# Start-up and first SSD group of block 0: constant loads, normalisation of the input, and the gate projection of the second group taken from un-normalised activations

A Trainium2 kernel in Tile, reviewed for correctness before it was run.

## The reference

~~~python
import math
import jax, jax.numpy as jnp
from jax import lax
import numpy as np
D_MODEL = 1024
BATCH = 1
SEQ = 2048
DEPTH = 1
N_META = 16
D_SSD = D_MODEL
SSD_HEAD_DIM = 64
SSD_HEADS = D_SSD // SSD_HEAD_DIM
SSD_GROUPS = 4
SSD_STATE = 128
SSD_CONV_K = 4
SSD_CHUNK = 128
SSD_CONV_DIM = D_SSD + 2 * SSD_GROUPS * SSD_STATE
GLA_HEADS = 4
GLA_DK = D_MODEL // 2
GLA_DV = D_MODEL
GLA_HEAD_K = GLA_DK // GLA_HEADS
GLA_HEAD_V = GLA_DV // GLA_HEADS
GLA_GATE_RANK = 16
GLA_GATE_TEMP = 16.0
GLA_CHUNK = 64
N_BRANCH = 2
D_BRANCH = D_MODEL
IN_WIDTHS = (
    D_SSD,
    SSD_CONV_DIM,
    SSD_HEADS,
    GLA_DK,
    GLA_DK,
    GLA_DV,
    GLA_DV,
    GLA_GATE_RANK,
    N_BRANCH * D_MODEL,
)
N_IN = sum(IN_WIDTHS)
EPS = 1e-6
kernel_name = "hybrid_ssd_gla_gated_merge"
def rmsnorm(x, w):
    xf = x.astype(jnp.float32)
    y = xf * lax.rsqrt(jnp.mean(xf * xf, axis=-1, keepdims=True) + EPS)
    return (y * w).astype(x.dtype)
def split_cols(t, widths):
    out, start = [], 0
    for w in widths:
        out.append(t[..., start:start + w])
        start += w
    return out
def causal_depthwise_conv(x, w, b):
    k = w.shape[0]
    out = lax.conv_general_dilated(
        x, w[:, None, :].astype(x.dtype), window_strides=(1,), padding=[(k - 1, 0)],
        dimension_numbers=('NWC', 'WIO', 'NWC'), feature_group_count=x.shape[-1])
    return out + b
def ssd_chunked(x, dt, a, bmat, cmat, chunk, state0):
    b, l, h, p = x.shape
    n = bmat.shape[-1]
    nc = l // chunk
    xc = x.reshape(b, nc, chunk, h, p)
    bc = bmat.reshape(b, nc, chunk, h, n)
    cc = cmat.reshape(b, nc, chunk, h, n)
    dtc = dt.reshape(b, nc, chunk, h)
    da = (dt * a.astype(jnp.float32)).reshape(b, nc, chunk, h).transpose(0, 3, 1, 2)
    da_cum = jnp.cumsum(da, axis=-1)
    causal = jnp.tril(jnp.ones((chunk, chunk), dtype=bool))
    seg = da_cum[..., :, None] - da_cum[..., None, :]
    decay = jnp.exp(jnp.where(causal, seg, -jnp.inf))
    scores = jnp.einsum('bzthn,bzshn->bhzts', cc, bc)
    y_diag = jnp.einsum('bhzts,bzsh,bzshp->bzthp', scores * decay, dtc, xc)
    decay_to_end = jnp.exp(da_cum[..., -1:] - da_cum)
    states = jnp.einsum('bzshn,bhzs,bzsh,bzshp->bzhpn', bc, decay_to_end, dtc, xc)
    chunk_decay = jnp.exp(da_cum[..., -1])
    def step(s, inp):
        st, dec = inp
        return dec[..., None, None] * s + st, s
    final, prev = lax.scan(step, state0,
                           (states.transpose(1, 0, 2, 3, 4), chunk_decay.transpose(2, 0, 1)))
    prev = prev.transpose(1, 0, 2, 3, 4)
    y_off = jnp.einsum('bzthn,bzhpn,bhzt->bzthp', cc, prev, jnp.exp(da_cum))
    return (y_diag + y_off).reshape(b, l, h, p), final
def gla_chunked(q, k, v, log_a, chunk, state0):
    b, l, h, dk = q.shape
    nc = l // chunk
    def to_chunks(t):
        return t.reshape(b, nc, chunk, h, t.shape[-1]).transpose(1, 0, 3, 2, 4)
    qc, kc, vc = to_chunks(q), to_chunks(k), to_chunks(v)
    gc = jnp.cumsum(to_chunks(log_a).astype(jnp.float32), axis=3)
    causal = jnp.tril(jnp.ones((chunk, chunk), dtype=bool))[:, :, None]
    def step(s, inp):
        qi, ki, vi, gi = inp
        o_inter = jnp.einsum('bhtk,bhkv->bhtv', qi * jnp.exp(gi), s)
        rel = gi[:, :, :, None, :] - gi[:, :, None, :, :]
        rel = jnp.exp(jnp.where(causal, rel, -jnp.inf))
        att = jnp.einsum('bhtk,bhsk,bhtsk->bhts', qi, ki, rel)
        o_intra = jnp.einsum('bhts,bhsv->bhtv', att, vi)
        g_last = gi[:, :, -1]
        k_dec = ki * jnp.exp(g_last[:, :, None, :] - gi)
        s_new = jnp.exp(g_last)[..., None] * s + jnp.einsum('bhsk,bhsv->bhkv', k_dec, vi)
        return s_new, o_inter + o_intra
    final, o = lax.scan(step, state0, (qc, kc, vc, gc))
    return o.transpose(1, 0, 3, 2, 4).reshape(b, l, h, vc.shape[-1]), final
def hybrid_layer(hres, norm_w, w_in, conv_w, conv_b, dt_bias, a_log, d_skip, ssd_norm_w,
                 gla_gate_w2, gla_gate_b, gla_norm_w, w_branch, w_out):
    b, l, _ = hres.shape
    m = N_META
    u = rmsnorm(hres, norm_w)
    proj = jnp.einsum('bld,dn->bln', u, w_in)
    z, xbc, dt_raw, q, k, v, g_gla, a_lr, merge_g = split_cols(proj, IN_WIDTHS)
    xbc = jax.nn.silu(causal_depthwise_conv(xbc, conv_w, conv_b))
    xs, bm, cm = split_cols(xbc, (D_SSD, SSD_GROUPS * SSD_STATE, SSD_GROUPS * SSD_STATE))
    xs = xs.reshape(b, l, SSD_HEADS, SSD_HEAD_DIM)
    rep = SSD_HEADS // SSD_GROUPS
    bm = jnp.repeat(bm.reshape(b, l, SSD_GROUPS, SSD_STATE), rep, axis=2)
    cm = jnp.repeat(cm.reshape(b, l, SSD_GROUPS, SSD_STATE), rep, axis=2)
    dt = jax.nn.softplus((dt_raw + dt_bias).astype(jnp.float32))
    a = -jnp.exp(a_log.astype(jnp.float32))
    s0 = jnp.zeros((b, SSD_HEADS, SSD_HEAD_DIM, SSD_STATE), jnp.float32)
    y_m, s_m = ssd_chunked(xs[:, :m], dt[:, :m], a, bm[:, :m], cm[:, :m], N_META, s0)
    y_r, _ = ssd_chunked(xs[:, m:], dt[:, m:], a, bm[:, m:], cm[:, m:], SSD_CHUNK, s_m)
    y = jnp.concatenate([y_m, y_r], axis=1) + d_skip[:, None] * xs
    y = y.reshape(b, l, D_SSD) * jax.nn.silu(z)
    y_ssd = rmsnorm(y.reshape(b, l, SSD_GROUPS, D_SSD // SSD_GROUPS),
                    ssd_norm_w.reshape(SSD_GROUPS, -1)).reshape(b, l, D_SSD)
    q = q.reshape(b, l, GLA_HEADS, GLA_HEAD_K) * (GLA_HEAD_K ** -0.5)
    k = k.reshape(b, l, GLA_HEADS, GLA_HEAD_K)
    v = v.reshape(b, l, GLA_HEADS, GLA_HEAD_V)
    gate_logit = jnp.einsum('blr,rk->blk', a_lr, gla_gate_w2) + gla_gate_b
    log_a = (jax.nn.log_sigmoid(gate_logit.astype(jnp.float32)) / GLA_GATE_TEMP)
    log_a = log_a.reshape(b, l, GLA_HEADS, GLA_HEAD_K)
    st0 = jnp.zeros((b, GLA_HEADS, GLA_HEAD_K, GLA_HEAD_V), jnp.float32)
    o_m, st_m = gla_chunked(q[:, :m], k[:, :m], v[:, :m], log_a[:, :m], N_META, st0)
    o_r, _ = gla_chunked(q[:, m:], k[:, m:], v[:, m:], log_a[:, m:], GLA_CHUNK, st_m)
    o = rmsnorm(jnp.concatenate([o_m, o_r], axis=1), gla_norm_w)
    y_gla = o.reshape(b, l, GLA_DV) * jax.nn.silu(g_gla)
    branches = jnp.stack([y_ssd.astype(y_gla.dtype), y_gla], axis=2)
    branch_proj = jnp.einsum('blnc,ncd->blnd', branches, w_branch)
    gates = jax.nn.sigmoid(merge_g.reshape(b, l, N_BRANCH, D_MODEL))
    merged = jnp.sum(gates * branch_proj, axis=2)
    return hres + jnp.einsum('bld,de->ble', merged, w_out)
def setup_inputs(seed: int = 0) -> dict:
    key = jax.random.key(seed)
    ks = jax.random.split(key, 16)
    f32 = jnp.float32
    nrm = jax.random.normal
    x = nrm(ks[0], (BATCH, SEQ, D_MODEL), f32)
    meta_tokens = nrm(ks[1], (N_META, D_MODEL), f32)
    norm_w = 1.0 + 0.02 * nrm(ks[2], (DEPTH, D_MODEL), f32)
    w_in = nrm(ks[3], (DEPTH, D_MODEL, N_IN), f32) * D_MODEL ** -0.5
    conv_w = nrm(ks[4], (DEPTH, SSD_CONV_K, SSD_CONV_DIM), f32) * SSD_CONV_K ** -0.5
    conv_b = 0.02 * nrm(ks[5], (DEPTH, SSD_CONV_DIM), f32)
    dt_init = jnp.exp(jax.random.uniform(ks[6], (DEPTH, SSD_HEADS), f32,
                                         minval=math.log(1e-3), maxval=math.log(1e-1)))
    dt_bias = dt_init + jnp.log(-jnp.expm1(-dt_init))
    a_log = jnp.log(jax.random.uniform(ks[7], (DEPTH, SSD_HEADS), f32, minval=1.0, maxval=16.0))
    d_skip = 1.0 + 0.1 * nrm(ks[8], (DEPTH, SSD_HEADS), f32)
    ssd_norm_w = 1.0 + 0.02 * nrm(ks[9], (DEPTH, D_SSD), f32)
    gla_gate_w2 = nrm(ks[10], (DEPTH, GLA_GATE_RANK, GLA_DK), f32) * GLA_GATE_RANK ** -0.5
    gla_gate_b = 0.5 * nrm(ks[11], (DEPTH, GLA_DK), f32)
    gla_norm_w = 1.0 + 0.02 * nrm(ks[12], (DEPTH, GLA_HEAD_V), f32)
    w_branch = nrm(ks[13], (DEPTH, N_BRANCH, D_BRANCH, D_MODEL), f32) * D_BRANCH ** -0.5
    w_out = nrm(ks[14], (DEPTH, D_MODEL, D_MODEL), f32) * D_MODEL ** -0.5
    final_norm_w = 1.0 + 0.02 * nrm(ks[15], (D_MODEL,), f32)
    return {"x": x, "meta_tokens": meta_tokens, "norm_w": norm_w, "w_in": w_in,
            "conv_w": conv_w, "conv_b": conv_b, "dt_bias": dt_bias, "a_log": a_log,
            "d_skip": d_skip, "ssd_norm_w": ssd_norm_w, "gla_gate_w2": gla_gate_w2,
            "gla_gate_b": gla_gate_b, "gla_norm_w": gla_norm_w, "w_branch": w_branch,
            "w_out": w_out, "final_norm_w": final_norm_w}
def reference(x, meta_tokens, norm_w, w_in, conv_w, conv_b, dt_bias, a_log, d_skip, ssd_norm_w,
              gla_gate_w2, gla_gate_b, gla_norm_w, w_branch, w_out, final_norm_w):
    b = x.shape[0]
    meta = jnp.broadcast_to(meta_tokens.astype(x.dtype)[None], (b, N_META, D_MODEL))
    h = jnp.concatenate([meta, x], axis=1)
    for i in range(DEPTH):
        h = hybrid_layer(h, norm_w[i], w_in[i], conv_w[i], conv_b[i], dt_bias[i], a_log[i],
                         d_skip[i], ssd_norm_w[i], gla_gate_w2[i], gla_gate_b[i], gla_norm_w[i],
                         w_branch[i], w_out[i])
    return rmsnorm(h, final_norm_w)[:, N_META:]
_drawn_inputs = setup_inputs
def setup_inputs(seed=0):
    import zlib
    import numpy as np
    out = dict(_drawn_inputs(seed))
    spreads = {}
    factors = {'norm_w': 3.013,
     'conv_b': 19.448,
     'ssd_norm_w': 200.0,
     'gla_norm_w': 106.192,
     'final_norm_w': 23.433,
     'd_skip': 62.073}
    for name, (base, spread) in spreads.items():
        noise = np.random.default_rng([zlib.crc32(name.encode()), seed]).standard_normal(out[name].shape)
        drawn = base * np.exp(spread * noise) if base else spread * noise
        out[name] = __import__('jax').numpy.asarray(drawn.astype(out[name].dtype))
    for name, factor in factors.items():
        out[name] = (out[name] * factor).astype(out[name].dtype)
    return out
~~~

## The kernel before

This version passed the check below.

Parts that the change does not touch are left out, as marked.

~~~python
from contextlib import ExitStack, nullcontext
import concourse.bass as bass
import concourse.tile as tile
from concourse import mybir
from concourse._compat import with_exitstack
F32 = mybir.dt.float32
F32R = mybir.dt.float32r
BF16 = mybir.dt.bfloat16
U8 = mybir.dt.uint8
AF = mybir.ActivationFunctionType
ALU = mybir.AluOpType
P = 128
D = 1024
KT = 8
META = 16
BLK = 512
NCH = BLK // P
SG = 4
GH = 4
NH = 16
EPS = 1e-6
NWR = 4
NSQ = 5
NT4 = 5
NACT = 8
NC1 = 6
SPINS = 14
LEVELS = (64, 32, 16, 8, 4, 2)
NMSK = len(LEVELS) + 1
QSCALE = 128.0 ** -0.5
ITEMP = 1.0 / 16.0
T_SSD = 0
T_GLA = 16
T_GATE = 32
@with_exitstack
def trunk_kernel(ctx: ExitStack, tc: tile.TileContext, xm, xmt, w_feat, w_tok, w_zm, w_br, w_o,
                 cf32, cmsk, pvec, fnw, hvec, gw2, out):
    nc = tc.nc
    seq = xm.shape[0] - META
    nblk = seq // BLK
    cnt = [0]
    def mk(pool, shape, dt, tag, bufs=None, **kw):
        cnt[0] += 1
        if bufs is not None:
            kw["bufs"] = bufs
        return pool.tile(shape, dt, tag=tag, name=f"{tag}_{cnt[0]}", **kw)
    base = ctx.enter_context(tc.tile_pool(name="base", bufs=1))
    wdram = ctx.enter_context(tc.tile_pool(name="wdram", bufs=1, space=bass.MemoryType.DRAM))
    dpool = ctx.enter_context(tc.tile_pool(name="dpool", bufs=2, space=bass.MemoryType.DRAM))
    mhalf = base.tile([P, 4], F32, name="mhalf")
    cst = base.tile([P, 4, P], F32, name="cst")
    hgw = base.tile([P, 2], F32, name="hgw")
    end_ot = base.tile([P, NCH, 256], F32, name="end_ot")
    end_gs = [base.tile([P, BLK], F32, name=f"end_g{j}") for j in range(2)]
    nc.vector.memset(mhalf, -0.5)
    def left(name):
        return wdram.tile([P, BLK], F32, tag=name, name=name, bufs=1)
    u_left = [[left(f"u_{b}_{kt}") for kt in range(KT)] for b in range(nblk)]
    y_left = [[[left(f"y{n}_{b}_{kt}") for kt in range(KT)] for b in range(nblk)] for n in range(2)]
    HB = BLK // 2
    UNIT = 2 * BLK
    nsb = seq // UNIT
    def make_sums(pool, tag, nb, braw, sums, j, c, store):
        cs = slice(c * HB, (c + 1) * HB)
        pair = [mk(pool, [P, 512], F32, tag, bufs=nb).rearrange("p (i c) -> p i c", i=2) for _ in range(2)]
        for r, (k, t) in zip((t[:, i] for t in pair for i in range(2)), ((0, 1), (0, 0), (1, 1), (1, 0))):
            nc.sync.dma_start(r, braw(4 * k + j, t)[:, cs])
        yield
        (b12, b11), (b22, b21) = [(t[:, 0], t[:, 1]) for t in pair]
        for o, x, y in ((b11, b12, b11), (b12, b22, b12), (b22, b22, b11), (b21, b21, b22)):
            (nc.vector if store is None else nc.gpsimd).tensor_tensor(o, x, y, op=ALU.subtract)
        if store is None:
            for dst, src in zip(sums, pair):
                late_store(dst[j][:, :, cs], src, 2)
            return
        yield
        yield
        for dst, src in zip(sums, pair):
            store.dma_start(dst[j][:, :, cs], src)
    stores, step_no = {}, [0]
    def late_store(dst, src, lag=1):
        stores.setdefault(step_no[0] + lag, []).append((dst, src))
    def new_sums(name):
        return [[wdram.tile([P, 2, BLK], F32, tag=f"{name}_t{i}_{j}", name=f"{name}_t{i}_{j}", bufs=1)
                 for j in range(4)] for i in range(2)]
    def braw_u(s):
        return lambda k, t: u_left[2 * s + t][k]
    def braw_y(n, s):
        return lambda k, t: y_left[n][2 * s + t][k]
# ... lines 90 to 104 left out
    outer = ctx.enter_context(tc.tile_pool(name="outer", bufs=1))
    first = ExitStack()
    early = first.enter_context(tc.tile_pool(name="early", bufs=2))
    upools = [outer, first.enter_context(tc.tile_pool(name="upool1", bufs=1))]
    wpool = first.enter_context(tc.tile_pool(name="wpool", bufs=3))
    bpool = first.enter_context(tc.tile_pool(name="bpool", bufs=1))
    wk = first.enter_context(tc.tile_pool(name="wk", bufs=2))
    sm = first.enter_context(tc.tile_pool(name="sm", bufs=4))
    const = first.enter_context(tc.tile_pool(name="const", bufs=1))
    pj = first.enter_context(tc.tile_pool(name="pj", bufs=3, space=bass.MemoryType.PSUM))
    pt = first.enter_context(tc.tile_pool(name="pt", bufs=3, space=bass.MemoryType.PSUM))
    pc = first.enter_context(tc.tile_pool(name="pc", bufs=2, space=bass.MemoryType.PSUM))
    def bank(pool, tag):
        return mk(pool, [P, 512], F32, tag)
    ident = cst[:, 0, :]
    tri = cst[:, 1, :]
    tris = cst[:, 2:4, :]
    pv = const.tile([P, 118], F32, name="pv")
    norm_w = pv[:, 0:8]
# ... lines 124 to 129 left out
    ones_r = const.tile([P, P], F32R, name="ones_r")
    ones = ones_r.bitcast(F32)
    ones_t = mk(wk, [P, P], F32, "bt")
    nc.vector.memset(ones_t, 1.0)
    nc.scalar.activation(ones_r, ones_t, AF.Copy)
    spin_bank = mk(pc, [P, 512], F32, "pc")
    def spin(n):
        for _ in range(n):
            nc.tensor.matmul(spin_bank[:, :P], ones_t, ones_t, start=True, stop=True)
    s_ssd = const.tile([P, SG, 256], F32, name="s_ssd")
    s_gla = const.tile([P, GH, 256], F32, name="s_gla")
    tails = const.tile([P, 16, 3], F32, name="tails")
    nc.vector.memset(tails, 0.0)
    kept, unsaved, early_w = {}, [], {}
    def load_w(key, src, low=None, staging=None):
        if key in early_w:
            return early_w.pop(key)
        n = src.shape[-1]
        raw = None if key in kept else mk(*staging or (early, [P, 512], F32, "wr", NWR))[:, :n]
        hl = mk(wpool, [P, 2, 512], F32R, "whl", bufs=4)[:, :, :n]
        if raw is None:
            nc.sync.dma_start(hl.bitcast(F32), kept[key])
        else:
            if low is None:
                save(2)
            nc.sync.dma_start(raw, src)
            if u_stores and len(kept) > 2:
                nc.sync.dma_start(*u_stores.pop(0))
            def parts(eng=nc.gpsimd):
                nc.scalar.activation(hl[:, 0], raw, AF.Copy)
                eng.tensor_tensor(hl[:, 1], raw, hl[:, 0].bitcast(F32), op=ALU.subtract)
                unsaved.append((kept[key], hl.bitcast(F32)))
            kept[key] = wdram.tile([P, 2, n], F32, tag="k_" + key, name="k_" + key, bufs=1)
            if low is None:
                parts()
            else:
                low.append(parts)
        return hl[:, 0], hl[:, 1]
    def save(n):
        while len(unsaved) > n:
            nc.sync.dma_start(*unsaved.pop(0))
    def accum(ps, stat, mov, first, last, **kw):
        (sh, sl), (mh, ml) = stat, mov
        nc.tensor.matmul(ps, sh, mh, start=first, stop=False, **kw)
        nc.tensor.matmul(ps, sh, ml, start=False, stop=False, **kw)
        nc.tensor.matmul(ps, sl, mh, start=False, stop=last, **kw)
    def proj_feat(key, src, segs, moving, halves=range(2), pss=None):
        pss = pss or [bank(pj, "pj") for _ in segs]
        for half in halves:
            h, lo = load_w(f"{key}_{half}", src[:, half * 512:(half + 1) * 512])
            for k4 in range(4):
                kt = half * 4 + k4
                cs = slice(k4 * P, (k4 + 1) * P)
                for ps, (a, n) in zip(pss, segs):
                    accum(ps[:, :n], (h[:, cs], lo[:, cs]), moving(kt, a, n), kt == 0, kt == KT - 1)
        return pss
    def proj_tok(key, src, u, starts, banks, width=256, per=2, both=None):
        nq = KT // per
        opened = set()
        for q0 in range(0, nq, 2):
            if q0 == nq // 2:
                yield
            ws = [load_w(f"{key}_{q}", src[:, q * per * width:(q + 1) * per * width]) for q in (q0, q0 + 1)]
            for i, ((bk, ps), a) in enumerate(zip(banks, starts)):
                for k2 in range(2 * per):
                    kt = q0 * per + k2
                    h, lo = ws[k2 // per]
                    cs = slice(k2 % per * width, (k2 % per + 1) * width)
                    if both is not None and i >= NCH:
                        for part in (h, lo):
                            nc.tensor.matmul(ps[:2 * META], both[:, kt], part[:, cs], start=kt == 0 and part is h,
                                             stop=kt == KT - 1 and part is lo)
                        continue
                    accum(ps[:, :width], tuple(t[:, kt, a:a + P] for t in u),
                          (h[:, cs], lo[:, cs]), bk not in opened, kt == KT - 1, skip_group_check=True)
                    opened.add(bk)
    def halves_of(pool, tag):
        bks = [bank(pool, tag) for _ in range(2)]
        return bks, [(i // 2, bks[i // 2][:, i % 2 * 256:(i % 2 + 1) * 256]) for i in range(4)]
    def rstd_of(ssq, n, scale):
# ... lines 210 to 212 left out
        return r
    def split(h, lo, src):
        nc.scalar.activation(h, src, AF.Copy)
        nc.vector.tensor_tensor(lo, src, h.bitcast(F32), op=ALU.subtract)
    u_stores = []
    u_pools_taken = []
    def u_pair(tt):
        pair = mk(upools[len(u_pools_taken) % 2], [P, 2, KT * (META + BLK)], F32R, "u")[:, :, :KT * tt]
        u_pools_taken.append(tt)
        return [pair[:, i].rearrange("p (k t) -> p k t", k=KT) for i in range(2)]
    def scale_u(kt, xk, rbc):
        nc.vector.scalar_tensor_tensor(xk, xk, norm_w[:, kt:kt + 1], rbc, op0=ALU.mult, op1=ALU.mult)
    def to_u(b, kt, xk, uh, ul):
        m0 = 0 if b else META
        nc.scalar.activation(uh[:, kt, :m0 + BLK], xk, AF.Copy)
        if b:
            nc.scalar.dma_start(u_left[b][kt], xk[:, m0:])
        else:
            u_stores.append((u_left[b][kt], xk[:, m0:]))
        nc.vector.tensor_tensor(ul[:, kt, :m0 + BLK], xk, uh[:, kt, :m0 + BLK].bitcast(F32), op=ALU.subtract)
    msk = const.tile([P, NMSK, P], U8, name="msk")
    hv = const.tile([P, 2, NH], F32, name="hv")
    hcw = const.tile([P, 16, 4], F32, name="hcw")
    hcb = const.tile([P, 16], F32, name="hcb")
    hsw = const.tile([P, 8], F32, name="hsw")
    nega = const.tile([P, NH], F32, name="nega")
    w2 = const.tile([48, 512], F32R, name="w2")
    def const_loads():
        nc.sync.dma_start(hv, hvec)
        w2r = mk(early, [P, META + BLK], F32, "acc", bufs=4)[:48, :512]
        for i in range(3):
            nc.sync.dma_start(w2r[16 * i:16 * i + 16, :], gw2)
        nc.sync.dma_start(cst[:, 2:], cf32[:, 2:])
        mstg = mk(wk, [P, D], F32, "tok4", bufs=NT4)[:, :NMSK * P]
        nc.sync.dma_start(mstg, cmsk)
        return w2r, mstg
    def first_consts(w2r, mstg):
        nc.vector.tensor_scalar(hcw, conv_w, 0.5, None, op0=ALU.mult)
        nc.vector.tensor_scalar(hcb, conv_b, 0.5, None, op0=ALU.mult)
# ... lines 252 to 254 left out
        nc.vector.tensor_scalar(nega, nega, -1.0, None, op0=ALU.mult)
        nc.scalar.activation(w2, w2r, AF.Copy)
        nc.vector.tensor_tensor(w2[32:48], w2r[32:48], w2[32:48].bitcast(F32), op=ALU.subtract)
        nc.vector.tensor_copy(msk.rearrange("p l t -> p (l t)"), mstg)
    def first_u():
        tt = META + BLK
        uh, ul = u_pair(tt)
        pair = mk(upools[1], [P, 2, KT * (META + BLK)], F32R, "u")
        xh, xl = [pair[:, i].rearrange("p (k t) -> p k t", k=KT) for i in range(2)]
        xs = [mk(wk, [P, META + BLK], F32, "act", bufs=NACT) for _ in range(KT)]
        zw, parts = {}, []
        def fetch_x(kt):
            (nc.scalar if kt in (1, 3) else nc.sync).dma_start(xs[kt], xmt[:, kt, :tt])
        def fetch_w(kt):
            zw[kt] = load_w(f"zm_{kt}", w_zm[:, kt * 288:(kt + 1) * 288], parts, kt > 3 and (wk, [P, BLK], F32, "sq", NSQ))
        nc.scalar.dma_start(pv, pvec)
        for kt in range(KT):
            fetch_x(kt)
            if kt < 4:
                fetch_w(kt)
        sq = [mk(wk, [P, 2, META + BLK], F32, "tok4", bufs=NT4) for _ in range(KT // 2)]
        total = [sq[0][:, 0], sq[2][:, 0]]
        def part_x(kt):
            nc.scalar.activation(xh[:, kt], xs[kt], AF.Identity, scale=norm_w[:, kt:kt + 1])
            nc.vector.scalar_tensor_tensor(xl[:, kt], xs[kt], norm_w[:, kt:kt + 1], xh[:, kt].bitcast(F32),
                                           op0=ALU.mult, op1=ALU.subtract)
        def square(kt, eng):
            dst = sq[kt // 2][:, kt % 2]
            if eng is nc.scalar:
                eng.activation(dst, xs[kt], AF.Square)
            else:
                eng.tensor_tensor(dst, xs[kt], xs[kt], op=ALU.mult)
        def add_square(kt):
            t = total[kt // 4]
            nc.vector.tensor_tensor(t, t, sq[kt // 2][:, kt % 2], op=ALU.add)
        banks = [bank(*pl) for pl in [(pj, "pj")] * 3 + [(pc, "pc")] * 2]
        at = [META + c * P for c in range(NCH)] + [0]
        n = len(at)
        def zm(kt, rows=range(n)):
            h, lo = zw[kt]
            for i in rows:
                c0 = 256 if i == NCH else 0
                accum(banks[i][:, c0:288], tuple(t[:, kt, at[i]:at[i] + P] for t in (xh, xl)),
                      (h[:, c0:288], lo[:, c0:288]), kt == 0, kt == KT - 1)
        ps = bank(pt, "pt")
        def tokens(j):
            for i, a in enumerate(at):
                nc.tensor.matmul(ps[:, 2 * i:2 * i + 2], total[j][:, a:a + P], ones[:, :2],
                                 start=j == 0 and i == 0, stop=j == 1, skip_group_check=True)
        spin(SPINS)
        V, S, G = nc.vector, nc.scalar, nc.gpsimd
        for kt in range(4):
            part_x(kt)
            parts[kt](V)
            if kt:
                square(kt - 1, S)
            if kt > 1:
                add_square(kt - 1)
            zm(kt)
        for kt in range(4, KT):
            fetch_w(kt)
        save(0)
        for kt in range(4, KT):
            square(kt - 1, S)
            part_x(kt)
            parts[kt](V)
            if kt != 5:
                add_square(kt - 1)
            if kt < 6:
                zm(kt)
            if kt == 4:
                tokens(0)
        square(KT - 1, S)
        add_square(KT - 1)
        tokens(1)
        low = []
        for key in ("s0_0", "s0_1", "s1_0", "s1_1"):
            t0, half = int(key[1]), int(key[3])
            early_w[key] = load_w(key, w_feat[T_SSD + t0][:, half * 512:(half + 1) * 512], low)
        nc.sync.dma_start(cst[:, :2], cf32[:, :2])
        staged = const_loads()
        save(0)
        r = mk(sm, [P, n], F32, "rs5", bufs=1)
        nc.vector.tensor_scalar(r, ps[:, :2 * n].rearrange("p (i two) -> p i two", two=2)[:, :, 0], 1.0 / D, EPS,
                                op0=ALU.mult, op1=ALU.add)
        nc.gpsimd.tensor_tensor(r, r, mhalf[:, 0:1].to_broadcast([P, n]), op=ALU.pow)
        low[0](G)
        low[1](G)
        first_consts(*staged)
        zm(6)
        rb, rm = bank(pt, "pt"), bank(pt, "pt")
        for c in range(NCH):
            nc.tensor.matmul(rb[:, c * P:(c + 1) * P], r[:, c:c + 1].to_broadcast([P, P]), ident,
                             start=True, stop=True)
        nc.tensor.matmul(rm[:, :META], r[:META, NCH:].to_broadcast([META, P]), ident[:META, :META],
                         start=True, stop=True)
        zm(7)
        rbc = s_gla.rearrange("p h c -> p (h c)")[:, :tt]
        nc.scalar.activation(rbc[:, META:], rb, AF.Copy)
        nc.scalar.activation(rbc[:, :META], rm[:, :META], AF.Copy)
        zt = [mk(wk, [P, 3, 288], F32, "tok4", bufs=NT4) for _ in range(2)]
        zr = [zt[i // 3][:, i % 3] for i in range(n)]
        for i in range(n):
            c0 = 256 if i == NCH else 0
            nc.scalar.activation(zr[i][:, c0:], banks[i][:, c0:288], AF.Identity, scale=r[:, i:i + 1])
        def scale(kt):
            scale_u(kt, xs[kt], rbc)
        def parts_u(kt):
            to_u(0, kt, xs[kt], uh, ul)
        def moving(kt, a, n):
            return tuple(t[:, kt, a:a + n] for t in (xh, xl))
        return (uh, ul), zr, moving, rbc, scale, parts_u, low[2:]
    def load_u(b):
        row0 = META + b * BLK
        uh, ul = u_pair(BLK)
        def fetch(src):
            xt = mk(early, [P, META + BLK], F32, "acc", bufs=4)[:, :BLK]
            nc.sync.dma_start(xt, src)
            return xt
        def fetch_rows(c):
            r0 = row0 + c * P
            return [fetch(xm[r0:r0 + P, i * BLK:(i + 1) * BLK]) for i in range(2)]
        def rows_rstd(xts, n):
            ss = mk(sm, [P, 1], F32, "ss")
            s2 = mk(sm, [P, 2], F32, "ss2")
            for i, xt in enumerate(xts):
                nc.scalar.activation(xt, xt, AF.Square, accum_out=s2[:, i:i + 1])
            nc.vector.tensor_tensor(ss, s2[:, 0:1], s2[:, 1:2], op=ALU.add)
            r = mk(sm, [P, 1], F32, "rs1")
            nc.vector.tensor_scalar(r[:n], ss[:n], 1.0 / D, EPS, op0=ALU.mult, op1=ALU.add)
            nc.gpsimd.tensor_tensor(r[:n], r[:n], mhalf[:n, 0:1], op=ALU.pow)
            return r
        rs = []
        rows = fetch_rows(0)
        yield
        for c in range(NCH):
            got, rows = rows, fetch_rows(c + 1) if c + 1 < NCH else None
            rs.append(rows_rstd(got, P))
            yield
        rb = bank(pt, "pt")
        for c in range(NCH):
            nc.tensor.matmul(rb[:, c * P:(c + 1) * P], rs[c].to_broadcast([P, P]), ident, start=True, stop=True)
        rbc = mk(early, [P, 3 + META + BLK], F32, "cin")[:, :BLK]
        nc.scalar.activation(rbc, rb, AF.Copy)
        cols = [fetch(xmt[:, kt, row0:row0 + BLK]) for kt in range(2)]
        yield
        for kt in range(KT):
            if kt + 2 < KT:
                cols.append(fetch(xmt[:, kt + 2, row0:row0 + BLK]))
            xk = cols[kt]
            scale_u(kt, xk, rbc)
            to_u(b, kt, xk, uh, ul)
            yield
        return uh, ul
    next_u = {}
    def fetch_u(b):
        next_u[b] = yield from load_u(b)
    class Block:
        pass
# ... lines 414 to 432 left out
    def dt_chain(o, psd):
# ... lines 434 to 437 left out
        def low_rank():
            for i in range(nck):
                nc.scalar.activation(
                    o.alr[:, i].rearrange("p (r c) -> p r c", c=16),
                    psd[i][:, 272:288].unsqueeze(1).to_broadcast([P, 3, 16]), AF.Copy)
        x = t80("dx")
        for i in range(nck):
# ... lines 445 to 460 left out
        nc.vector.tensor_tensor(ln, ln, e, op=ALU.subtract)
        dt = tkd[:, :nck]
        nc.vector.scalar_tensor_tensor(dt, x, 0.0, ln, op0=ALU.max, op1=ALU.add)
        nc.vector.tensor_tensor(x, dt, nega.unsqueeze(1).to_broadcast([P, nck, NH]), op=ALU.mult)
        yield
        ps = bank(pt, "pt")
# ... lines 467 to 481 left out
        if m0:
            nc.scalar.activation(ecu[:, :nck], tkc[:, :nck], AF.Exp)
            yield
        nc.vector.tensor_tensor(wde[:, :nck], wde[:, :nck], dt, op=ALU.mult)
        if not m0:
            nc.scalar.activation(ecu[:, :nck], tkc[:, :nck], AF.Exp)
# ... lines 488 to 492 left out
        if m0:
            yield
        nc.scalar.activation(cr, ps[:NH], AF.Copy)
        nc.scalar.dma_start(o.cumd, cr)
    def gates(o):
        m0, tt, chunks, g_all = o.m0, o.tt, o.chunks, o.g_all
        ast = mk(wk, [P, META + BLK], F32R, "act", bufs=NACT)[:48, :tt]
        for a, n in ([(0, META), (m0, BLK)] if m0 else [(0, BLK)]):
            ps = bank(pt, "pt")
            for i, (ca, cn) in enumerate(chunks):
                if a <= ca < a + n:
                    nc.tensor.transpose(ps[:48, ca - a:ca - a + cn], o.alr[:cn, i], ident[:cn, :cn])
            nc.scalar.activation(ast[:, a:a + n], ps[:48, :n], AF.Copy)
            nc.vector.tensor_tensor(ast[:32, a:a + n], ps[:32, :n], ast[:32, a:a + n].bitcast(F32),
                                    op=ALU.subtract)
            nc.scalar.activation(ast[:16, a:a + n], ps[:16, :n], AF.Copy)
        yield
        for h2 in range(0, GH, 2):
# ... lines 511 to 516 left out
                    nc.tensor.matmul(ps[:, :n], w2[:, h * P:(h + 1) * P], ast[:, a:a + n],
                                     start=True, stop=True)
                    nc.vector.tensor_scalar(gm[:, a:a + n], ps[:, :n], gb, 0.0, op0=ALU.add, op1=ALU.min)
                    nc.scalar.activation(g_all[:, h, a:a + n], ps[:, :n], AF.Abs, bias=gb)
            ga = g_all[:, h2:h2 + 2, :tt]
            nc.scalar.activation(ga, ga, AF.Exp, scale=-1.0)
            nc.scalar.activation(ga, ga, AF.Ln, bias=1.0)
            yield
            for h in (h2, h2 + 1):
                nc.vector.tensor_tensor(gmt[:, h % 2, :tt], gmt[:, h % 2, :tt], g_all[:, h, :tt], op=ALU.subtract)
                for a, n in chunks:
                    nc.vector.tensor_tensor_scan(g_all[:, h, a:a + n], ones[:, :n], gmt[:, h % 2, a:a + n], 0.0,
                                                 op0=ALU.mult, op1=ALU.add)
                yield
    def ssd_proj(o, g):
        m0, tt = o.m0, o.tt
        feats = []
        zs = mk(wk, [P, NCH, 256], F32, "tok4", bufs=NT4)
        if g == 0:
            pss = [bank(*pl) for pl in [(pj, "pj")] * 3 + [(pt, "pt")]]
            yield from proj_tok("zm", w_zm, o.u, o.starts, list(enumerate(pss)), 288, 1)
            begin(dt_chain(o, pss))
            done = [(ps[:, :256], zs[:, c]) for c, ps in enumerate(pss[:NCH])]
        else:
            if m0 and g == 1:
                o.both = mk(early, [P, KT, 2 * META], F32R, "both", bufs=1)
                nc.scalar.activation(o.both[:, :, :META], o.u[0][:, :, :META].bitcast(F32), AF.Copy)
                nc.vector.tensor_copy(o.both[:, :, META:], o.u[1][:, :, :META].bitcast(F32))
            pss, places = halves_of(pj, "pj")
            yield from proj_tok(f"z{g}", w_tok[g], o.u, o.starts, places)
            done = [(ps, zs[:, 2 * r:2 * r + 2].rearrange("p c f -> p (c f)")) for r, ps in enumerate(pss)]
        for ps, dst in done:
            nc.scalar.activation(dst, ps, AF.Tanh, scale=0.5)
            nc.vector.scalar_tensor_tensor(dst, dst, 1.0, ps, op0=ALU.add, op1=ALU.mult)
        yield
        for j in range(4):
            ti = g * 4 + j
            pss = proj_feat(f"s{ti}", w_feat[T_SSD + ti], o.segs_all, o.mov)
            cin = mk(early, [P, 3 + META + BLK], F32, "cin")
            acc = mk(early, [P, META + BLK], F32, "acc", bufs=4)[:, :tt]
            nc.scalar.activation(cin[:, 0:3], tails[:, ti, :], AF.Copy)
            for ps, (a, n) in zip(pss, o.segs_all):
                nc.scalar.activation(cin[:, 3 + a:3 + a + n], ps[:, :n], AF.Copy)
                nc.scalar.activation(acc[:, a:a + n], ps[:, :n], AF.Identity, scale=hcw[:, ti, 3:4],
                                     bias=hcb[:, ti:ti + 1])
            nc.gpsimd.tensor_copy(tails[:, ti, :], cin[:, tt:tt + 3])
            for k in range(3):
                nc.vector.scalar_tensor_tensor(acc, cin[:, k:k + tt], hcw[:, ti, k:k + 1], acc,
                                               op0=ALU.mult, op1=ALU.add)
            f = mk(wk, [P, META + BLK], F32, "act", bufs=NACT)
            nc.scalar.activation(f[:, :tt], acc, AF.Tanh)
            nc.vector.scalar_tensor_tensor(f[:, :tt], f[:, :tt], 1.0, acc, op0=ALU.add, op1=ALU.mult)
            feats.append(f)
            yield
        begin(ssd_scan(o, g, feats, zs))
    def first_group():
        u, zr, moving, rbc, scale, parts_u, low = first_u()
        o = new_block(0, u)
        tt = o.tt
        zs = mk(wk, [P, NCH, 256], F32, "tok4", bufs=NT4)
        dt = dt_chain(o, zr[NCH:] + zr[:NCH])
        cins, accs, feats = {}, {}, {}
        ready = []
        def fetch_s(j):
            for half in range(2):
                key = f"s{j}_{half}"
                early_w[key] = load_w(key, w_feat[T_SSD + j][:, half * 512:(half + 1) * 512], ready)
        def split_w():
            while ready:
                ready.pop(0)()
        def product(j, between=lambda: None):
            pss = None
            for half in range(2):
                pss = proj_feat(f"s{j}", w_feat[T_SSD + j], o.segs_all, moving, [half], pss)
                if half == 0:
                    between()
            return pss
        def evict(j, pss):
            cins[j] = cin = mk(early, [P, 3 + META + BLK], F32, "cin")
            accs[j] = acc = mk(early, [P, META + BLK], F32, "acc", bufs=4)[:, :tt]
            nc.scalar.activation(cin[:, 0:3], tails[:, j, :], AF.Copy)
            for ps, (a, n) in zip(pss, o.segs_all):
                nc.vector.tensor_tensor(cin[:, 3 + a:3 + a + n], ps[:, :n], rbc[:, a:a + n], op=ALU.mult)
            nc.scalar.activation(acc, cin[:, 3:3 + tt], AF.Identity, scale=hcw[:, j, 3:4], bias=hcb[:, j:j + 1])
            nc.gpsimd.tensor_copy(tails[:, j, :], cin[:, tt:tt + 3])
        def taps(j):
            for k in range(3):
                nc.vector.scalar_tensor_tensor(accs[j], cins[j][:, k:k + tt], hcw[:, j, k:k + 1], accs[j],
                                               op0=ALU.mult, op1=ALU.add)
        def squash(j):
            feats[j] = f = mk(wk, [P, META + BLK], F32, "act", bufs=NACT)
            nc.scalar.activation(f[:, :tt], accs[j], AF.Tanh)
        def gated(j):
            nc.vector.scalar_tensor_tensor(feats[j][:, :tt], feats[j][:, :tt], 1.0, accs[j],
                                           op0=ALU.add, op1=ALU.mult)
        def store_u(n):
            for _ in range(min(n, len(u_stores))):
                nc.sync.dma_start(*u_stores.pop(0))
        scale(0)
        scale(1)
        next(dt)
        scale(2)
        scale(3)
        p0 = product(0)
        for part in low:
            part()
        next(dt)
        parts_u(0)
        parts_u(1)
        fetch_s(2)
        store_u(2)
        save(0)
        evict(0, p0)
        split_w()
        next(dt)
        p1 = product(1, lambda: next(dt))
        fetch_s(3)
        save(0)
        taps(0)
        squash(0)
        next(dt)
        parts_u(2)
        parts_u(3)
        store_u(2)
        evict(1, p1)
        split_w()
        gated(0)
        p2 = product(2, lambda: next(dt))
        for q in range(2):
            early_w[f"z1_{q}"] = load_w(f"z1_{q}", w_tok[1][:, q * 512:(q + 1) * 512], ready)
        save(0)
        taps(1)
        scale(4)
        scale(5)
        squash(1)
        next(dt, None)
        parts_u(4)
        evict(2, p2)
        split_w()
        gated(1)
        p3 = product(3)
        parts_u(5)
        store_u(2)
        taps(2)
        squash(2)
        scale(6)
        scale(7)
        for c in range(NCH):
            nc.scalar.activation(zs[:, c], zr[c][:, :256], AF.Tanh, scale=0.5)
        parts_u(6)
        evict(3, p3)
        parts_u(7)
        store_u(2)
        gated(2)
        taps(3)
        squash(3)
        gated(3)
        for c in range(NCH):
            nc.vector.scalar_tensor_tensor(zs[:, c], zs[:, c], 1.0, zr[c][:, :256], op0=ALU.add, op1=ALU.mult)
        begin(ssd_scan(o, 0, [feats[j] for j in range(4)], zs))
        return o
    cbs = {}
    def fetch_cb(o, g, c):
        cbs[g, c] = cb = mk(early, [P, 4, P], F32, "cb", bufs=3)
        nc.scalar.dma_start(cb, o.cumd[4 * g:4 * g + 4, c * P:(c + 1) * P].unsqueeze(0).to_broadcast([P, 4, P]))
    def ssd_scan(o, g, feats, zs):
        m0, ci0 = o.m0, o.ci0
        tkd, tkc, wde, ecu, dec = o.tkd, o.tkc, o.wde, o.ecu, o.dec
        x0, x1, bf, cf = feats
        fetch_cb(o, g, 0)
        fetch_cb(o, g, 1)
        yield
        hs = slice(4 * g, 4 * g + 4)
        def hb(t, n):
            return t.unsqueeze(2).to_broadcast([n, 4, 64])
        if m0:
            ps = bank(pt, "pt")
            for j, f in enumerate((x0, x1, bf)):
                nc.tensor.transpose(ps[:META, j * P:(j + 1) * P], f[:, :META], ident)
            xw = mk(wk, [P, 4, 64], F32, "c1", bufs=NC1)
            nc.vector.tensor_tensor(xw[:META], ps[:META, :256].rearrange("p (a c) -> p a c", c=64),
                                    hb(wde[:META, 0, hs], META), op=ALU.mult)
            btm = mk(wk, [P, P], F32, "bt")
            nc.scalar.activation(btm[:META], ps[:META, 256:384], AF.Copy)
        def meta_state():
            ps = bank(pc, "pc")
# ... lines 703 to 706 left out
        for c in range(NCH):
            a = m0 + c * P
            nc.tensor.matmul(sc[:, c * P:(c + 1) * P], bf[:, a:a + P], cf[:, a:a + P], start=True, stop=True)
        scm = mk(wk, [P, NCH, P], F32, "sq", bufs=NSQ)
        nc.vector.tensor_tensor(scm, sc.rearrange("p (c t) -> p c t", t=P),
                                tri.unsqueeze(1).to_broadcast([P, NCH, P]), op=ALU.mult)
# ... lines 713 to 715 left out
        def before(c):
# ... lines 717 to 731 left out
            bt = mk(wk, [P, P], F32, "bt")
            nc.scalar.activation(bt, ps[:, 256:384], AF.Copy)
            dm = mk(wk, [P, 4, P], F32, "sq", bufs=NSQ)
            for h in range(4):
                nc.vector.tensor_scalar(dm[:, h], cb[:, h], o.ntc[:, ci, 4 * g + h:4 * g + h + 1], 0.0,
# ... lines 737 to 740 left out
        def after(c):
# ... lines 742 to 759 left out
            nc.vector.tensor_tensor(yof, yof, yt[:, c], op=ALU.add)
            nc.vector.tensor_tensor(yt[:, c], yof, zs[:, c], op=ALU.mult)
            jk = mk(wk, [P, 256], BF16, "junk", bufs=1)
            nc.scalar.activation(jk, yt[:, c], AF.Square, accum_out=ssq[:, c:c + 1])
# ... lines 764 to 775 left out
        for c in range(NCH):
            nc.scalar.activation(yt[:, c], yt[:, c], AF.Identity, scale=r[:, c:c + 1])
        yield
        for j in range(2):
# ... lines 780 to 782 left out
            yo = mk(wk, [P, BLK], F32, "gg", bufs=4)
            nc.scalar.activation(yo, ps, AF.Identity, scale=hsw[:, 2 * g + j:2 * g + j + 1])
            nc.scalar.dma_start(y_left[0][o.b][2 * g + j], yo)
    def gla_keys(o, h):
        t0 = T_GLA + 4 * h
        qs = mk(wk, [P, META + BLK], F32, "act", bufs=NACT)
        ps, = proj_feat(f"g{t0}", w_feat[t0], o.segs_real, o.mov)
        nc.scalar.activation(qs[:, :BLK], ps, AF.Copy, scale=QSCALE)
        yield
        kf = mk(wk, [P, META + BLK], F32, "act", bufs=NACT)
        for ps, (a, n) in zip(proj_feat(f"g{t0 + 1}", w_feat[t0 + 1], o.segs_all, o.mov), o.segs_all):
            nc.scalar.activation(kf[:, a:a + n], ps[:, :n], AF.Copy)
        return qs, kf
    def gla_values(o, h):
# ... lines 797 to 799 left out
        vm = None
        pss, places = halves_of(pj, "pj")
        if m0:
            vm = mk(wk, [P, 256], F32, "c1", bufs=NC1)[:2 * META]
            pv5 = bank(pt, "pt")
            places.append((2, pv5[:, :256]))
        yield from proj_tok(f"v{h}", w_tok[SG + h], o.u, o.starts + [0] * o.ci0, places, both=o.both)
        if m0:
            nc.scalar.activation(vm, pv5[:2 * META, :256], AF.Copy)
        for r, ps in enumerate(pss):
            split(*[t[:, 2 * r:2 * r + 2].rearrange("p c f -> p (c f)") for t in (vh, vl)], ps)
        return (vh, vl), vm
    def gla_gates(o, h, gs):
        t0 = T_GLA + 4 * h
        end = o.b == nblk - 1 and h == GH - 1
        for j in range(2):
            pss = None
# ... lines 817 to 1085 left out
    def pool2(name, bufs, **kw):
        return second.enter_context(tc.tile_pool(name=name, bufs=bufs, reuse_waits="tile", **kw))
# ... lines 1088 to 1101 left out
    m_left = [[wdram.tile([P, 4, BLK], F32, tag=f"m_{b}_{j}", name=f"m_{b}_{j}", bufs=1) for j in range(2)]
              for b in range(nblk)]
    USES = {2: (0, 0), 5: (1, 1), 4: (1, 0), 3: (0, 1)}
# ... lines 1105 to 1113 left out
    class Stage:
# ... lines 1115 to 1131 left out
        def load_a(self, n):
            def raw(i, j):
                return raw_a(self.araw(n, i, j))
            if n not in self.a:
# ... lines 1136 to 1259 left out
    PS = (1, 2, 6, 7, 5, 3, 4)
# ... lines 1261 to 1265 left out
    AHEAD, LOAD = 5, 7.5
# ... lines 1267 to 1371 left out
def kernel(**inputs):
# ... lines 1373 to 1377 left out
    for name, a in _layout(inputs).items():
        a = _np.ascontiguousarray(a)
        arrays[f"in_{name}"] = a
        args.append(nc.dram_tensor(f"in_{name}", a.shape, mybir.dt.from_np(a.dtype), kind="ExternalInput").ap())
    shape = inputs["x"].shape
    args.append(nc.dram_tensor("out_h", shape[1:], F32, kind="ExternalOutput").ap())
# ... lines 1384 to 1388 left out
~~~

## The change

The change shortens the kernel's opening. Constants are fetched and prepared earlier, one more step of the first token projection joins the main loop, and fewer warm-up matmuls are issued. The z projection of group 1 in block 0 now reads the un-normalised pair `xh`, `xl` and multiplies each token row by its reciprocal RMS from `r` afterwards, as the first group already does. The normalised pair `uh`, `ul` is therefore needed later, so its scaling and splitting are spread behind the four products of the first group, and the small `both` operand is built at group 2.

~~~diff
--- before.py
+++ after.py
@@ -23,9 +23,9 @@
 NSQ = 5
 NT4 = 5
 NACT = 8
 NC1 = 6
-SPINS = 14
+SPINS = 11
 LEVELS = (64, 32, 16, 8, 4, 2)
 NMSK = len(LEVELS) + 1
 QSCALE = 128.0 ** -0.5
 ITEMP = 1.0 / 16.0
@@ -313,58 +313,60 @@
             zm(kt)
         for kt in range(4, KT):
             fetch_w(kt)
         save(0)
+        nc.sync.dma_start(cst[:, :2], cf32[:, :2])
+        staged = const_loads()
         for kt in range(4, KT):
             square(kt - 1, S)
             part_x(kt)
             parts[kt](V)
             if kt != 5:
                 add_square(kt - 1)
-            if kt < 6:
+            if kt < 7:
                 zm(kt)
             if kt == 4:
                 tokens(0)
+            if kt == 5:
+                save(0)
         square(KT - 1, S)
         add_square(KT - 1)
         tokens(1)
+        first_consts(*staged)
         low = []
         for key in ("s0_0", "s0_1", "s1_0", "s1_1"):
             t0, half = int(key[1]), int(key[3])
             early_w[key] = load_w(key, w_feat[T_SSD + t0][:, half * 512:(half + 1) * 512], low)
-        nc.sync.dma_start(cst[:, :2], cf32[:, :2])
-        staged = const_loads()
         save(0)
         r = mk(sm, [P, n], F32, "rs5", bufs=1)
         nc.vector.tensor_scalar(r, ps[:, :2 * n].rearrange("p (i two) -> p i two", two=2)[:, :, 0], 1.0 / D, EPS,
                                 op0=ALU.mult, op1=ALU.add)
         nc.gpsimd.tensor_tensor(r, r, mhalf[:, 0:1].to_broadcast([P, n]), op=ALU.pow)
         low[0](G)
         low[1](G)
-        first_consts(*staged)
-        zm(6)
+        zm(7)
         rb, rm = bank(pt, "pt"), bank(pt, "pt")
         for c in range(NCH):
             nc.tensor.matmul(rb[:, c * P:(c + 1) * P], r[:, c:c + 1].to_broadcast([P, P]), ident,
                              start=True, stop=True)
         nc.tensor.matmul(rm[:, :META], r[:META, NCH:].to_broadcast([META, P]), ident[:META, :META],
                          start=True, stop=True)
-        zm(7)
-        rbc = s_gla.rearrange("p h c -> p (h c)")[:, :tt]
-        nc.scalar.activation(rbc[:, META:], rb, AF.Copy)
-        nc.scalar.activation(rbc[:, :META], rm[:, :META], AF.Copy)
         zt = [mk(wk, [P, 3, 288], F32, "tok4", bufs=NT4) for _ in range(2)]
         zr = [zt[i // 3][:, i % 3] for i in range(n)]
         for i in range(n):
             c0 = 256 if i == NCH else 0
             nc.scalar.activation(zr[i][:, c0:], banks[i][:, c0:288], AF.Identity, scale=r[:, i:i + 1])
+        rbc = s_gla.rearrange("p h c -> p (h c)")[:, :tt]
+        nc.scalar.activation(rbc[:, META:], rb, AF.Copy)
+        nc.scalar.activation(rbc[:, :META], rm[:, :META], AF.Copy)
         def scale(kt):
             scale_u(kt, xs[kt], rbc)
+            u_stores.append((u_left[0][kt], xs[kt][:, META:]))
         def parts_u(kt):
-            to_u(0, kt, xs[kt], uh, ul)
+            split(uh[:, kt], ul[:, kt], xs[kt])
         def moving(kt, a, n):
             return tuple(t[:, kt, a:a + n] for t in (xh, xl))
-        return (uh, ul), zr, moving, rbc, scale, parts_u, low[2:]
+        return (uh, ul), (xh, xl), r, zr, moving, rbc, scale, parts_u, low[2:]
     def load_u(b):
         row0 = META + b * BLK
         uh, ul = u_pair(BLK)
         def fetch(src):
@@ -537,14 +539,20 @@
             yield from proj_tok("zm", w_zm, o.u, o.starts, list(enumerate(pss)), 288, 1)
             begin(dt_chain(o, pss))
             done = [(ps[:, :256], zs[:, c]) for c, ps in enumerate(pss[:NCH])]
         else:
-            if m0 and g == 1:
+            if m0 and g == 2:
                 o.both = mk(early, [P, KT, 2 * META], F32R, "both", bufs=1)
                 nc.scalar.activation(o.both[:, :, :META], o.u[0][:, :, :META].bitcast(F32), AF.Copy)
                 nc.vector.tensor_copy(o.both[:, :, META:], o.u[1][:, :, :META].bitcast(F32))
+            raw = m0 and g == 1
             pss, places = halves_of(pj, "pj")
-            yield from proj_tok(f"z{g}", w_tok[g], o.u, o.starts, places)
+            yield from proj_tok(f"z{g}", w_tok[g], o.raw if raw else o.u, o.starts, places)
+            if raw:
+                banks, pss = pss, [mk(wk, [P, BLK], F32, "sq", bufs=NSQ) for _ in range(2)]
+                for c in range(NCH):
+                    cs = slice(c % 2 * 256, (c % 2 + 1) * 256)
+                    nc.scalar.activation(pss[c // 2][:, cs], banks[c // 2][:, cs], AF.Identity, scale=o.r[:, c:c + 1])
             done = [(ps, zs[:, 2 * r:2 * r + 2].rearrange("p c f -> p (c f)")) for r, ps in enumerate(pss)]
         for ps, dst in done:
             nc.scalar.activation(dst, ps, AF.Tanh, scale=0.5)
             nc.vector.scalar_tensor_tensor(dst, dst, 1.0, ps, op0=ALU.add, op1=ALU.mult)
@@ -569,10 +577,11 @@
             feats.append(f)
             yield
         begin(ssd_scan(o, g, feats, zs))
     def first_group():
-        u, zr, moving, rbc, scale, parts_u, low = first_u()
+        u, raw, r, zr, moving, rbc, scale, parts_u, low = first_u()
         o = new_block(0, u)
+        o.raw, o.r = raw, r
         tt = o.tt
         zs = mk(wk, [P, NCH, 256], F32, "tok4", bufs=NT4)
         dt = dt_chain(o, zr[NCH:] + zr[:NCH])
         cins, accs, feats = {}, {}, {}
@@ -611,21 +620,18 @@
                                            op0=ALU.add, op1=ALU.mult)
         def store_u(n):
             for _ in range(min(n, len(u_stores))):
                 nc.sync.dma_start(*u_stores.pop(0))
+        next(dt)
         scale(0)
         scale(1)
-        next(dt)
-        scale(2)
-        scale(3)
         p0 = product(0)
         for part in low:
             part()
         next(dt)
-        parts_u(0)
-        parts_u(1)
+        scale(2)
         fetch_s(2)
-        store_u(2)
+        store_u(3)
         save(0)
         evict(0, p0)
         split_w()
         next(dt)
@@ -633,45 +639,47 @@
         fetch_s(3)
         save(0)
         taps(0)
         squash(0)
+        parts_u(0)
         next(dt)
-        parts_u(2)
-        parts_u(3)
-        store_u(2)
         evict(1, p1)
         split_w()
         gated(0)
         p2 = product(2, lambda: next(dt))
         for q in range(2):
             early_w[f"z1_{q}"] = load_w(f"z1_{q}", w_tok[1][:, q * 512:(q + 1) * 512], ready)
         save(0)
         taps(1)
-        scale(4)
-        scale(5)
         squash(1)
         next(dt, None)
-        parts_u(4)
+        parts_u(1)
         evict(2, p2)
         split_w()
         gated(1)
         p3 = product(3)
-        parts_u(5)
-        store_u(2)
+        scale(3)
+        store_u(1)
         taps(2)
         squash(2)
+        parts_u(2)
+        evict(3, p3)
+        for c in range(NCH):
+            nc.scalar.activation(zs[:, c], zr[c][:, :256], AF.Tanh, scale=0.5)
+        gated(2)
+        parts_u(3)
+        taps(3)
+        scale(4)
+        scale(5)
+        squash(3)
+        parts_u(4)
+        parts_u(5)
+        gated(3)
         scale(6)
         scale(7)
-        for c in range(NCH):
-            nc.scalar.activation(zs[:, c], zr[c][:, :256], AF.Tanh, scale=0.5)
         parts_u(6)
-        evict(3, p3)
         parts_u(7)
-        store_u(2)
-        gated(2)
-        taps(3)
-        squash(3)
-        gated(3)
+        store_u(4)
         for c in range(NCH):
             nc.vector.scalar_tensor_tensor(zs[:, c], zs[:, c], 1.0, zr[c][:, :256], op0=ALU.add, op1=ALU.mult)
         begin(ssd_scan(o, 0, [feats[j] for j in range(4)], zs))
         return o
~~~

## The check

The check is the build for the chip, then a run in the instruction-level simulator with its race detector on. The run must end, and the outputs must be finite and agree with the reference within bounds. The ways it can end:

A. it passes
B. a data race: two accesses to the same memory (SBUF, PSUM or DRAM) that nothing orders, a PSUM bank conflict among them
C. a semaphore race: a wait that different increments can meet, or an increment or clear that is not ordered with a wait and can change what the wait sees
D. deadlock or hang: instructions wait on each other for ever, whether the build finds the cycle, the simulator stops, or the run times out
E. NaN or inf turns up in an output or on the way
F. wrong values: finite, but they differ from the reference by more than the check allows
G. a read of memory that was never written or still holds another tile's data, or an access out of bounds
H. the build refuses the kernel: no space, an operand or instruction that the hardware rules do not allow, or a check of the builder such as low-precision accumulation
I. the chip stops the program with an error

## The review, before the run

**Slots of tag `act` (least trust).** Eight `xs` tiles fill all `NACT = 8` slots.
- `squash(0)` first writes `feats[0]` before the code reaches `parts_u(0)`, the last reader of `xs[0]`. The same holds for `squash(1)`/`parts_u(1)` and `squash(2)`/`parts_u(2)`. The old order had freed two slots before `squash(0)`.
- A strictly in-order ACT stream would deadlock here. Tile may schedule other ready work while a first write waits for a slot.
- `parts_u(0)` needs `scale(0)`, which is earlier, and the free `uh` slot. It does not need `feats[0]`. The store of `xs[0]` is issued by `fetch_s(2)`, also earlier.
- So `xs[0]` frees, then `squash(0)` runs. `scale(1)` and `scale(2)` likewise precede their squashes. There is no cycle.

**Slots of `tok4` (5).** First writes now run `sq[0]`, `sq[1]`, `mstg`, `sq[2]`, `sq[3]`, exactly five. The two `zt` tiles wait for `add_square`, `tokens` and the mask copy in `first_consts`, all earlier in the code.

**Slots of `acc` (4).** `w2r` comes first, then four `accs`. The fifth tile needs `w2r` released, and `first_consts` has read it by then.

**Slots of `whl` (4).** `s0_0` and `s0_1` need `zm_4` and `zm_5` consumed and saved. `zm(4)` and `zm(5)` run in the loop and `save(0)` at `kt == 5` stores both. `zm_6` and `zm_7` are saved after the `low` loads, before the `s1` halves split.

**Slots of `sq` (5).** The two new `pss` tiles join `scm` and the `dm` tiles of the background scan. They are written and read without a yield, by ACT and DVE only. The `dm` write shown uses group 0 data, so likely nothing waits in a circle. Part of the scan is not shown.

**`xh`, `xl` in `upool1`.** They now live until the z1 matmuls. Block 1's `u_pair` uses the same single slot, but its first write waits for the release after all readers. Those matmuls need nothing from block 1.

**`u_left` stores.** `scale` queues eight.
- Two leave through `load_w` in `fetch_s(2)`, one through `store_u(3)` (capped by the list), one through `store_u(1)`, four through `store_u(4)`. The total is eight.
- Each is queued after its in-place `scale_u`, and `xs[kt]` is not written again.

**`dt_chain`.** There are seven `next` calls before and after, in the same order relative to the products.

**z1 arithmetic.** `xh + xl` is `x * norm_w`, and `r[:, c]` belongs to tokens `META + c*P`, from `at`.
- `proj_tok` should use the same starts for block 0. Bank `c // 2`, half `c % 2` matches `halves_of`.
- The scale comes before the tanh and before the product with `ps`, so both see the normalised z.
- For later blocks `m0` is 0 and `raw` is falsy.
- `banks, pss = pss, [...]` evaluates its right side first.
- `r` has its own tag `rs5` with one tile, so nothing reuses it.

**`uh`, `ul`.** `split(uh[:, kt], ul[:, kt], xs[kt])` covers all `META + BLK` columns for all eight `kt`, before group 1's feature projections read them.

**`both`.** It is built at group 2 and read in `gla_values`. If a GLA head of block 0 ran between groups 1 and 2, it would be missing, or None and give wrong meta values. The driver is not shown. `end` being the last block's last GLA head suggests that GLA follows SSD.

**PSUM.** `zm` keeps its five banks, starts at `kt == 0` and stops at `kt == 7`. `zm(7)` now precedes `rb` and `rm`, which lie in other banks. `zr` is evicted before the products take `pj`. The accumulation flags of `tokens` are unchanged.

**Initialisation and space.** `cst[:, :2]` is loaded earlier than its first use. No tag grows. `SPINS` only sets the warm-up length.

Chances: A 82%, B 1%, C 1%, D 7%, E 1%, F 3%, G 2%, H 3%, I 0%.

Forecast: A

## The result

The version deadlocked.

~~~text
DeadlockException: Deadlock detected!
Tile act_84_769 (needed by I-770, InstActivation from kernel.py::617) is waiting for a slot of tag 'act' of pool 'wk' (bufs=8); all of that tag's slots are held by act_10_280, act_11_281, act_12_282, act_5_275, act_6_276, act_7_277, act_8_278, act_9_279.
Tile pj_88_793 (needed by I-797, InstMatmult from kernel.py::173) is waiting for a slot of tag 'pj' of pool 'pj' (bufs=3); all of that tag's slots are held by pj_76_701, pj_77_702, pj_87_792.
Tile wr_112_1051 (needed by I-1053, InstDMACopy from kernel.py::155) is waiting for a slot of tag 'wr' of pool 'early' (bufs=4); all of that tag's slots are held by wr_80_756, wr_82_760, wr_91_849, wr_93_853.
If the tiles on a line above must be live at the same time, raise bufs= for their tag or give some of them another tag.
  line 1392, in kernel: with tile.TileContext(nc, schedule_with_timeline_sim=True) as tc:
~~~

## The repair

A later version passed the same check. Against the failing version:

~~~diff
--- before.py
+++ after.py
@@ -633,41 +633,41 @@
         store_u(3)
         save(0)
         evict(0, p0)
         split_w()
         next(dt)
         p1 = product(1, lambda: next(dt))
         fetch_s(3)
         save(0)
         taps(0)
+        parts_u(0)
         squash(0)
-        parts_u(0)
         next(dt)
         evict(1, p1)
         split_w()
         gated(0)
         p2 = product(2, lambda: next(dt))
         for q in range(2):
             early_w[f"z1_{q}"] = load_w(f"z1_{q}", w_tok[1][:, q * 512:(q + 1) * 512], ready)
         save(0)
         taps(1)
+        parts_u(1)
         squash(1)
         next(dt, None)
-        parts_u(1)
         evict(2, p2)
         split_w()
         gated(1)
         p3 = product(3)
         scale(3)
         store_u(1)
+        parts_u(2)
         taps(2)
         squash(2)
-        parts_u(2)
         evict(3, p3)
         for c in range(NCH):
             nc.scalar.activation(zs[:, c], zr[c][:, :256], AF.Tanh, scale=0.5)
         gated(2)
         parts_u(3)
         taps(3)
         scale(4)
         scale(5)
         squash(3)
~~~

## Which parts matter

Each of these was run through the same check:

- only the part of the repair at lines 642 to 643 (from `squash(0)`) of the failing version: deadlocked, as before
- only the part of the repair at lines 653 to 655 (from `squash(1)`) of the failing version: deadlocked, as before
- only the part of the repair at lines 662 to 664 (from `taps(2)`) of the failing version: deadlocked, as before
- the repair without its part at lines 642 to 643 (from `squash(0)`) of the failing version: deadlocked, as before
- the repair without its part at lines 653 to 655 (from `squash(1)`) of the failing version: deadlocked, as before
- the repair without its part at lines 662 to 664 (from `taps(2)`) of the failing version: deadlocked, as before

## Why

**Who holds the slots.** `mk` numbers every tile that it makes. `ones_t`, `spin_bank` and the two `u` tiles take 1 to 4, so the eight `xs` tiles are `act_5` to `act_12`. These are exactly the holders in the message, and they fill all `NACT = 8` slots.

**Who waits.** Line 617 is the tanh in `squash`: `nc.scalar.activation(f[:, :tt], accs[j], AF.Tanh)`. The tile is `act_84`. `fetch_s(3)` takes four numbers (`wr_80`, a `whl`, `wr_82`, a `whl`). The next `mk` call in the code that is shown is the one in `squash(0)`, so `act_84` is `feats[0]`.

**Code order.** The failing lines are:
- `squash(0)`
- `parts_u(0)`

The waiter comes first. The last reader of `xs[0]`, which is `split(uh[:, kt], ul[:, kt], xs[kt])`, comes second. That split begins with `nc.scalar.activation(h, src, AF.Copy)`, on the same engine as the waiting tanh. The scheduler did not bring that activation forward, so `xs[0]` was never released and `squash(0)` never got a slot. The store of `xs[0]` is earlier in the code and is not what held it.

**The other two lines follow from the stopped ScalarE stream.**
- By the numbering, `pj_76` and `pj_77` are the two banks of `product(1)`, and `pj_87` and `pj_88` those of `product(2)`. `evict(1)` must empty the first pair. It comes after `squash(0)` and `parts_u(0)`, and its products that read the banks run on VectorE, behind the subtract of `parts_u(0)`, which needs the ScalarE copy of the same split. With three `pj` slots, `pj_88` cannot start.
- `wr_80` and `wr_82` are the raw halves of `fetch_s(3)`. The `split_w()` after `evict(1)` frees them, and it begins with a ScalarE copy. `wr_91` and `wr_93` fit the first two z1 loads, which are split later still. A later load finds all four `wr` slots taken.

**Three inversions.** The count of `xs` tiles freed in code order before each `squash`, against the count needed, is:

| | freed, failing | needed |
|---|---|---|
| `squash(0)` | 0 | 1 |
| `squash(1)` | 1 | 2 |
| `squash(2)` | 2 | 3 |
| `squash(3)` | 4 | 4 |

The version before the change had `parts_u(0)` and `parts_u(1)` ahead of `squash(0)`, and `parts_u(2)` and `parts_u(3)` ahead of `squash(1)`, so every count was met.

**The repair.** It moves `parts_u(0)`, `parts_u(1)` and `parts_u(2)` ahead of the matching `squash`. The freed counts become 1, 2, 3, 4. This is a cure: the slot is released by work that precedes its need. No part alone passed, and leaving out any one part deadlocked again, as the table predicts for three separate inversions.

In the second and third parts `parts_u` also crosses `next(dt, None)` and `taps(2)` respectively. By the count only crossing `squash` matters; those smaller moves were not run.

**Not involved.** The repair leaves these in place and passes: `SPINS = 11`, the earlier constant loads, `zm(6)` in the loop, the z1 projection from `o.raw`, `both` at group 2, and the new `u_stores` handling.

**Not settled.** No run shows why the scheduler did not issue the activation of `parts_u(0)` first. The messages of the partial repairs are not printed. By the count a ninth `act` slot would also do, but that was not run and the free space is not shown.

## On a chip

The build stops, so this version never reaches a chip. The same order of ScalarE instructions would hang there: the Trainium skill's page "TensorE: Matmul & The Clock Gate" says ScalarE's queue is strict FIFO, so a tanh waiting for a buffer that cannot be released before a later ScalarE copy has run would wait for ever. That is reasoned from the page and the code, not run.

## The review in hindsight

The review found the right place, ranked it least trustworthy, and even wrote "A strictly in-order ACT stream would deadlock here." It then dismissed the fault with "Tile may schedule other ready work while a first write waits for a slot" and "There is no cycle."

The unchecked step was to turn "may" into "will". It checked that `parts_u(0)` has no data dependence on `feats[0]`. It had named the ACT stream, but took it for granted that the scheduler would move the release forward on it. `split` opens with `nc.scalar.activation`, so the release sits behind the waiting tanh on ScalarE.

Its other observation, "The old order had freed two slots before `squash(0)`", was the evidence to follow. Counting freed against needed slots at each `squash` gives 0/1, 1/2, 2/3 and 4/4, three shortfalls where the passing version had none.

Its sentence "`scale(1)` and `scale(2)` likewise precede their squashes" checked that the input of `parts_u` is ready in time, not that `parts_u`, the last reader, is issued before the squash. The weight on D, 7%, was too low for a place where the argument rested wholly on reordering.

## What to carry to other kernels

When a change moves a tile's last reader, walk the code in order and count, at each first write of that tag, how many slots earlier lines have already released. Inside a `tc.manual_schedule` region that fixes the order on the engines concerned, a shortfall is a likely deadlock even if no data dependence closes a cycle, above all when the releasing instruction runs on the same engine as the waiting one. Do not count on the scheduler to pull the release forward there. Repeat the count for every repetition of the pattern, since here each of three inversions was fatal alone.
